# A change to a kernel

A Trainium2 kernel in raw Bass. Each change is traced through the code before it is run; then its result is given, and at the end why.

## The inputs

From the reference program:

~~~python
D_MODEL = 1024
BATCH = 1
SEQ = 512
DEPTH = 2
CTX_LEN = 256
GRID_W = 64
HA = 8
DH_A = 64
DV_A = 2 * DH_A
D_A = HA * DV_A
ROPE_BASE = 10000.0
Q_BLOCK = 128
F_GROUPS = 4
F_GROUP_W = 128
D_F = F_GROUPS * F_GROUP_W
HC = 8
HS_C = 64
D_C = HC * HS_C
LORA_W = 64
LORA_A = 64
LORA_G = 128
D_CS = 2 * D_C + 2 * LORA_W + 2 * LORA_A
D_CO = D_C + LORA_G
N_BRANCH = 3
D_FF = 2816
CONV_W = 3
LN_EPS = 1e-5
GN_EPS = HS_C * 1e-5
HEAD_NORM_EPS = 1e-5
IN_GROUPS = (('q', HA * 2 * DH_A), ('k', HA * 2 * DH_A), ('v', D_A), ('f', D_F),
             ('cs', D_CS), ('co', D_CO), ('gate', N_BRANCH * D_MODEL))
D_IN = 2 * HA * 2 * DH_A + D_A + D_F + D_CS + D_CO + N_BRANCH * D_MODEL
kernel_name = 'hybrid_diffattn_fnet_rwkv7_prefix_block'
_drawn_inputs = setup_inputs
def setup_inputs(seed: int = 0) -> dict:
    key = jax.random.key(seed)
    ks = iter(jax.random.split(key, 40))
    f32 = jnp.float32
    L, D = DEPTH, D_MODEL
    beta = (8.0 * DEPTH) ** -0.25
    def nrm(shape, scale):
        return scale * jax.random.normal(next(ks), shape, f32)
    def unif(shape, lo, hi):
        return jax.random.uniform(next(ks), shape, f32, lo, hi)
    return {
        'x': nrm((BATCH, SEQ, D), 1.0),
        'c': nrm((BATCH, D), 1.0),
        'ctx': nrm((BATCH, CTX_LEN, D), 1.0),
        'c_ctx': nrm((D,), 1.0),
        'ada_w': nrm((L, D, 6 * D), 0.5 * D ** -0.5),
        'ada_b': nrm((L, 6 * D), 0.01),
        'w_in': nrm((L, D, D_IN), D ** -0.5),
        'lam_qk': nrm((L, 4, DH_A), 0.1),
        'subln_g': 1.0 + nrm((L, DV_A), 0.02),
        'tshift_mu': unif((L, 2, D_CS + D_CO), 0.0, 0.5),
        'rw_w0': unif((L, 2, D_C), -5.0, 0.0),
        'rw_w2': nrm((L, 2, LORA_W, D_C), 0.5 * LORA_W ** -0.5),
        'rw_a0': nrm((L, 2, D_C), 0.5),
        'rw_a2': nrm((L, 2, LORA_A, D_C), 0.5 * LORA_A ** -0.5),
        'rw_g2': nrm((L, LORA_G, D_C), LORA_G ** -0.5),
        'rw_kk': 1.0 + nrm((L, D_C), 0.1),
        'rw_ka': 1.0 + nrm((L, D_C), 0.1),
        'rw_rk': nrm((L, HC, HS_C), 0.1),
        'rw_lnw': 1.0 + nrm((L, D_C), 0.02),
        'rw_lnb': nrm((L, D_C), 0.02),
        'w_pa': nrm((L, D_A, D), D_A ** -0.5),
        'w_pf': nrm((L, D_F, D), D_F ** -0.5),
        'w_pc': nrm((L, D_C, D), D_C ** -0.5),
        'w_o': nrm((L, D, D), beta * D ** -0.5),
        'ln1_g': 1.0 + nrm((L, D), 0.02),
        'ln1_b': nrm((L, D), 0.02),
        'ffn_up': nrm((L, D, 2 * D_FF), D ** -0.5),
        'ffn_conv': nrm((L, CONV_W, D_FF), CONV_W ** -0.5),
        'ffn_conv_b': nrm((L, D_FF), 0.02),
        'ffn_down': nrm((L, D_FF, D), beta * D_FF ** -0.5),
        'ln2_g': 1.0 + nrm((L, D), 0.02),
        'ln2_b': nrm((L, D), 0.02),
    }
def setup_inputs(seed=0):
    import zlib
    import numpy as np
    out = dict(_drawn_inputs(seed))
    spreads = {}
    factors = {'ctx': 3.386,
     'ada_b': 8.0,
     'lam_qk': 8.0,
     'subln_g': 43.045,
     'rw_w2': 8.0,
     'rw_a0': 6.398,
     'rw_a2': 7.756,
     'rw_kk': 8.0,
     'rw_ka': 6.442,
     'rw_rk': 3.454,
     'rw_lnw': 64.0,
     'rw_lnb': 52.939,
     'ffn_conv_b': 21.412}
    for name, (base, spread) in spreads.items():
        noise = np.random.default_rng([zlib.crc32(name.encode()), seed]).standard_normal(out[name].shape)
        drawn = base * np.exp(spread * noise) if base else spread * noise
        out[name] = __import__('jax').numpy.asarray(drawn.astype(out[name].dtype))
    for name, factor in factors.items():
        out[name] = (out[name] * factor).astype(out[name].dtype)
    return out
~~~

## The kernel

This version passes the check below. Parts that the changes do not touch are left out, as marked.

~~~python
import math
from contextlib import ExitStack, contextmanager
import numpy as np
import concourse.bass as bass
from concourse import mybir
F32 = mybir.dt.float32
I32 = mybir.dt.int32
F32R = mybir.dt.float32r
ALU = mybir.AluOpType
ACT = mybir.ActivationFunctionType
AX = mybir.AxisListType
P = 128
D_MODEL, SEQ, CTX_LEN, DEPTH, GRID_W = 1024, 512, 256, 2, 64
TOK = SEQ + CTX_LEN
KT = D_MODEL // P
# ... lines 16 to 22 left out
CTILES = D_C // P
# ... lines 24 to 35 left out
C = 64
GCOL = CTILES * P
# ... lines 38 to 45 left out
def tables():
# ... lines 47 to 54 left out
    m = [row == col, row > col, row < col, row >= col, row <= col, low(1), low(1).T]
    t["masks"] = np.ascontiguousarray(np.concatenate([np.stack(m, 1)] * 2, 0).astype(np.float32))
    lv = [low(b) for b in LEVELS[1:]] + [low(b).T for b in LEVELS[1:]]
# ... lines 58 to 73 left out
        both = np.stack([np.cos(at) * s, -np.sin(at) * s])
# ... lines 75 to 79 left out
    def sem(name):
        if name not in sems:
            sems[name] = nc.alloc_semaphore(nc.get_next_instruction_name() + "_" + name)
        return sems[name]
# ... lines 84 to 93 left out
def program(nc, A, out):
    with ExitStack() as top:
        def sb(scope, name, shape, dt=F32):
            return scope.enter_context(nc.sbuf_tensor(nc.get_next_instruction_name() + "_" + name, shape, dt))
        ps = top.enter_context(nc.psum_tensor("ps", [P, 4096], F32))
        bank = lambda b, n=512, o=0: ps[:, b * 512 + o:b * 512 + o + n]
# ... lines 100 to 114 left out
        with ExitStack() as sc, stage(nc) as (block, sem):
            rows = [sb(sc, f"rows{i}", [P, P]) for i in range(2 * DEPTH)]
# ... lines 117 to 121 left out
            for l in range(DEPTH):
                ra, rb = rows[2 * l], rows[2 * l + 1]
# ... lines 124 to 150 left out
            def _(pe):
                pe.wait_ge(sem("rows_in"), 16 * len(row_src))
                pe.wait_ge(sem("const_in"), 48)
                for i, src in enumerate(rows):
# ... lines 155 to 181 left out
        def modulation(l):
            with ExitStack() as sc, stage(nc) as (block, sem):
# ... lines 184 to 197 left out
                def _(act):
                    act.activation(sg[:, :, :], raw, ACT.Sigmoid).then_inc(sem("sig"), 1)
                    for n in range(NC):
                        act.wait_ge(sem("w_used"), n + 1)
                        act.activation(row[:, n, :], ps[0:2, (n % 4) * 512:(n % 4 + 1) * 512], ACT.Copy).then_inc(sem("row"), 1)
# ... lines 203 to 214 left out
                def _(pe):
                    pe.wait_ge(sem("silu"), 1)
                    for n in range(NC):
# ... lines 218 to 220 left out
                        for k in range(KT):
                            m = pe.matmul(ps[0:2, (n % 4) * 512:(n % 4 + 1) * 512], cc[:, k, :], w[:, n % SL, k, :],
# ... lines 223 to 228 left out
        def norm(l, i_shift, i_scale, nt, h):
            lat, ctx = LT, nt - LT
            n_tok = nt * P
            with ExitStack() as sc, stage(nc) as (block, sem):
# ... lines 233 to 262 left out
                def _(pe):
                    pe.wait_ge(sem("xn"), nt)
                    for j in range(KT):
# ... lines 266 to 269 left out
                        m.then_inc(sem("T"), 1)
                @block.scalar
                def _(act):
                    act.wait_ge(sem("var"), 1)
                    act.activation(rs[:, 0:nt], rs[:, 0:nt], ACT.Sqrt).then_inc(sem("std"), 1)
                    for j in range(KT):
                        act.wait_ge(sem("T"), j + 1)
# ... lines 277 to 296 left out
        def split_hi(act, sem, rings, n, kt=KT):
# ... lines 298 to 302 left out
        def split_lo(eng, sem, rings, n, kt=KT):
# ... lines 304 to 319 left out
        def rwkv_inputs(l, h, last):
            with ExitStack() as s2, stage(nc) as (block, sem):
# ... lines 322 to 328 left out
                p_of = lambda t: ps[:, (t % 4) * 1024:(t % 4) * 1024 + TOK]
# ... lines 330 to 421 left out
        def rwkv_scan(l, s2, h, last):
# ... lines 423 to 431 left out
            W1T, Btm, Ktm, Vtm, QB, QK = (two(n) for n in ("W1T", "Btm", "Ktm", "Vtm", "QB", "QK"))
            spare = x[:, :, :].rearrange("p t d -> p (t d)")
            Kttm, NAT, T, TT, Y, MT = ([spare[:, (2 * i + d) * GCOL:(2 * i + d + 1) * GCOL] for d in range(2)] for i in range(6))
            MV, U, W2s = Y, T, NAT
            sg, Lr, EN, a, Bh, Bp = (two(n) for n in ("sg", "Lr", "EN", "a", "Bh", "Bp"))
            L, Lx = sb(s2, "L", G), sb(s2, "Lx", G)
            g3 = lambda ap: ap.rearrange("p (t c) -> p t c", t=CTILES)
            g8 = lambda ap: ap.rearrange("p (g c) -> p g c", c=C)
            kI, vI, rI, kkI = (two(n) for n in ("k_in", "v_in", "r_in", "kk_in"))
            kd, Kt, Rt = kI, kkI, rI
            loraI = sb(s2, "lora_in", [P, 2, 2, P])
            rings = weight_rings(s2, 3, 2)
            res = sb(s2, "result", [P, 2, TOK])
            w_src = A["w_in"][l].rearrange("(k p) n -> p k n", p=P)
            cols = lambda name, d: pa[l][:, PA[name] + 4 * d:PA[name] + 4 * d + 4]
            with stage(nc) as (block, sem):
                @block.sync
                def _(sp):
                    sp.dma_start(masks[:, :, :], A["masks"]).then_inc(sem("in"), 16)
                    sp.dma_start(lvm[:, :, :], A["lvmasks"]).then_inc(sem("in"), 16)
                    sp.wait_ge(sem("zero"), 1)
                    for d in range(2):
                        sp.dma_start(w2[64 * d:64 * d + 64, d, :], A["rw_w2"][l, d]).then_inc(sem("in"), 16)
                        sp.dma_start(a2[64 * d:64 * d + 64, d, :], A["rw_a2"][l, d]).then_inc(sem("in"), 16)
                    sp.wait_ge(sem("in"), 96)
                @block.gpsimd
                def _(pool):
                    pool.memset(w2[:, :, :], 0.0)
                    pool.memset(a2[:, :, :], 0.0).then_inc(sem("zero"), 1)
                    pool.memset(S[0][:, :], 0.0)
                @block.vector
                def _(dve):
                    dve.memset(reset[:, :, :], 1.0).then_inc(sem("one"), 1)
                    dve.wait_ge(sem("one"), 1)
                    dve.memset(g8(reset[:, 0, :])[:, :, 0:1], 0.0)
                    dve.memset(g8(reset[:, 1, :])[:, :, C - 1:C], 0.0)
            def groups(base, n, want_y, fillers):
                slots = [(j + i, c + i * P, per, LAT if last and j not in (J_V, J_K) else BOTH)
                         for j, c, per in fillers for i in range(per)]
                pieces = [(s, w) for s, (_, _, _, widths) in enumerate(slots) for w in widths]
                ends = [sum(p <= s for p, _ in pieces) for s in range(len(slots))]
                parts = []
                for i, (s, w) in enumerate(pieces):
                    parts += [(i, s, w, range(0, 4)), (i, s, w, range(4, 8))] if w == BOTH[0] else [(i, s, w, range(8))]
                lv = 3 if len(parts) > 22 else 2
                counts = [("z", 3), ("prod0", 2), ("prod1", 1)] + [(f"level{n}", lv) for n in range(5)]
                counts += [(p, 1) for p in ("W2", "U0", "S0", "U1", "YR0")] + [("end", len(parts))]
                span, first = {}, 0
# ... lines 480 to 486 stand in the diff
                    chunk_of = lambda d, q: q if d == 0 else 1 - q
                    HT = [(hh, t) for t in range(CTILES) for hh in range(2)]
                    hc = lambda hh, t: (hh * CTILES + t) * C
                    tc = lambda t, i: t * P + i * C
                    rows = lambda i: slice(64 * i, 64 * i + 64)
                    @block.sync
                    def _(sp):
                        def load(s):
                            _, c, per, _ = slots[s]
                            load_weights(sp, sem, rings, s, w_src[:, :, bass.ds(g * (per * P) + c, P)])
                        def load_in(d, name, dst, src):
                            sp.dma_start(dst, src).then_inc(sem(f"{name}{d}"), 16)
                        for d in range(2):
                            load_in(d, "lora", loraI[:, d, :, :], raw_d[:, R_W:R_A + 1, bass.ds(at[d], P)])
                        for d in range(2):
                            load_in(d, "k", g3(kI[d][:, :]), raw_of(R_K, d))
                            load_in(d, "kk", g3(kkI[d][:, :]), raw_of(R_KK, d))
                            load(d)
                            if want_y:
                                load_in(d, "r", g3(rI[d][:, :]), raw_of(R_R, d))
                            load_in(d, "v", g3(vI[d][:, :]), raw_of(R_V, d))
                        load(2)
                        for s, (j, _, per, widths) in enumerate(slots):
                            if s + 3 < len(slots):
                                load(s + 3)
                            w = sum(w for _, w in widths)
                            sp.wait_ge(sem("result"), ends[s])
                            sp.dma_start(proj_d[bass.ds(g * per + j, 1), :, 0:w].rearrange("j p n -> p (j n)"),
                                         res[:, s % 2, 0:w]).then_inc(sem(f"stored{s % 2}"), 16)
                        if want_y:
                            for d in range(2):
                                sp.wait_ge(sem("Ysum"), d + 1)
                                sp.dma_start(y_d[:, d, :, bass.ds(at[d], P)], g3(sg[d][:, :])).then_inc(sem("y_out"), 16)
                            sp.wait_ge(sem("y_out"), 32)
                            for d in range(2):
                                sp.wait_ge(sem(f"rk_out{d}"), 16)
                        for s in range(len(slots) - 2, len(slots)):
                            sp.wait_ge(sem(f"stored{s % 2}"), 16 * (s // 2 + 1))
                    @block.gpsimd
                    def _(pool):
                        def split(s):
                            pool.wait_ge(sem(f"w_in{s % 3}"), 16 * (s // 3 + 1))
                            pool.tensor_copy(rings[1][:, s % 2, :, :], rings[0][:, s % 3, :, :]).then_inc(sem("w_hi"), 1)
                            split_lo(pool, sem, rings, s)
                        split(0)
                        split(1)
                        for s in range(2, len(slots)):
                            pool.wait_ge(sem("piece"), ends[s - 2])
                            split(s)
                    @block.tensor
                    def _(pe):
                        def fill(point, i0=0, n=None):
                            a0, a1 = span[point]
                            for i, s, (c0, n_c), ks in parts[a0 + i0:a1 if n is None else min(a0 + i0 + n, a1)]:
                                if ks[0] == 0:
                                    pe.wait_ge(sem("w_lo"), s + 1)
                                    if i >= 2:
                                        pe.wait_ge(sem("result"), i - 1)
                                whi, wlo = slot(rings, s)
                                for k in ks:
                                    for v, (w, hv) in enumerate(((whi, h[0]), (whi, h[1]), (wlo, h[0]))):
                                        m = pe.matmul(bank(6 + i % 2, n_c), w[:, k, :], hv[:, k, c0:c0 + n_c],
                                                      start=k == 0 and v == 0, stop=k == KT - 1 and v == 2)
                                if ks[-1] == KT - 1:
                                    m.then_inc(sem("piece"), 1)
                        for d in range(2):
                            pe.wait_ge(sem(f"lora{d}"), 16)
                            for i, w in enumerate((w2, a2)):
                                for t in range(CTILES):
                                    m = pe.matmul(bank((4, 0)[d] + i, P, t * P), w[:, d, t * P:(t + 1) * P], loraI[:, d, i, :],
                                                  start=True, stop=True)
                            m.then_inc(sem("z"), 1)
                        fill("z")
                        for d in range(2):
                            pe.wait_ge(sem("fm"), n_fm * (d + 1))
                            if d:
# ... lines 563 to 584 stand in the diff
                            for b, src in ((0, Kt[d]), (1, Bp[d]), (2, Lr[d]), (3, vI[d])):
                                for t in range(CTILES):
                                    m = pe.transpose(bank(b, P, t * P), src[:, t * P:(t + 1) * P], ident[:, :])
                                m.then_inc(sem("tmm"), 1)
                        def diag(b, stat, mov, name):
                            for hh, t in HT:
                                for i in range(2):
                                    c0 = hc(hh, t)
# ... lines 593 to 609 stand in the diff
                                for i in range(2):
                                    m = pe.matmul(ps[rows(i), d * 512 + hc(hh, t):d * 512 + hc(hh, t) + C],
                                                  MT[d][rows(i), hc(hh, t):hc(hh, t) + C],
                                                  Vtm[d][rows(i), tc(t, hh):tc(t, hh) + C], start=True, stop=True)
                            m.then_inc(sem("MVmm"), 1)
                        for d in range(2):
                            pe.wait_ge(sem(f"T{d}"), 6)
                        for d in range(2):
                            if d:
                                pe.wait_ge(sem("W1"), d)
                            for t in range(CTILES):
                                for i in range(2):
                                    for hh in range(2):
                                        m = pe.matmul(ps[rows(hh), (2 + i) * 512 + t * C:(2 + i) * 512 + (t + 1) * C],
                                                      Kttm[d][rows(i), tc(t, hh):tc(t, hh) + C],
                                                      TT[d][rows(i), hc(hh, t):hc(hh, t) + C], start=True, stop=True)
                            m.then_inc(sem("W1mm"), 1)
                        for d in range(2):
                            pe.wait_ge(sem("MV"), d + 1)
                            diag(4 + d, TT[d], MV[d], "W2mm")
                        fill("W2")
                        for q in range(2):
                            if q == 0:
                                pe.wait_ge(sem("W1"), 2)
                                pe.wait_ge(sem("W2"), 4)
                            else:
                                pe.wait_ge(sem("S"), 1)
                            for t in range(CTILES):
                                for d in range(2):
                                    i = chunk_of(d, q)
                                    for hh in range(2):
                                        m = pe.matmul(ps[rows(i), hh * 512 + t * C:hh * 512 + (t + 1) * C],
# ... lines 642 to 658 stand in the diff
                        if want_y:
                            for d in range(2):
                                for t in range(CTILES):
                                    for i in range(2):
                                        q = chunk_of(d, i)
                                        for hh in range(2):
                                            m = pe.matmul(ps[rows(hh), (4 + d) * 512 + tc(t, i):(4 + d) * 512 + tc(t, i) + C],
                                                          S[q][rows(hh), (d * CTILES + t) * C:(d * CTILES + t + 1) * C],
                                                          Rt[d][rows(hh), tc(t, i):tc(t, i) + C], start=True, stop=True)
                                m.then_inc(sem("YRmm"), 1)
                                if d == 0:
# ... lines 670 to 684 stand in the diff
                        fill("end")
                    @block.scalar
                    def _(act):
                        def copy_pieces(*points):
                            for p in points:
                                for i, s, (c0, n_c), ks in parts[span[p][0]:span[p][1]]:
                                    if ks[-1] == KT - 1:
                                        if s >= 2:
                                            act.wait_ge(sem(f"stored{s % 2}"), 16 * (s // 2))
                                        act.wait_ge(sem("piece"), i + 1)
                                        act.activation(res[:, s % 2, c0:c0 + n_c], bank(6 + i % 2, n_c), ACT.Copy).then_inc(sem("result"), 1)
                        for d in range(2):
                            act.wait_ge(sem("z"), d + 1)
                            for b, name, dst in (((4, 0)[d], "w0", sg), ((5, 1)[d], "a0", a)):
                                for t in range(CTILES):
                                    m = act.activation(dst[d][:, t * P:(t + 1) * P], bank(b, P, t * P), ACT.Sigmoid,
                                                       bias=cols(name, d)[:, t:t + 1])
                            m.then_inc(sem("sig"), 1)
                        for d in range(2):
                            act.wait_ge(sem("sums"), 3 * d + 3)
                            act.activation(Lx[:, :], Lx[:, :], ACT.Exp, scale=-DECAY).then_inc(sem("exp"), 1)
                            act.activation(EN[d][:, :], L[:, :], ACT.Exp, scale=DECAY).then_inc(sem("exp"), 1)
                            last_t = C - 1 if d == 0 else 0
                            for q in range(2):
                                i = chunk_of(d, q)
                                act.activation(PC[:, q, d, :], g3(L[:, :])[:, :, i * C + last_t], ACT.Exp, scale=-DECAY)
                            act.activation(Lr[d][:, :], Lr[d][:, :], ACT.Exp, scale=-DECAY).then_inc(sem("exp"), 1)
                            act.wait_ge(sem("exp"), 4 * d + 3)
                            act.activation(L[:, :], L[:, :], ACT.Exp, scale=-DECAY).then_inc(sem("exp"), 1)
                        copy_pieces("z")
                        for d in range(2):
                            for n_tm, (b, dst) in enumerate(((0, Kttm), (1, Btm), (2, Ktm), (3, Vtm))):
                                act.wait_ge(sem("tmm"), 4 * d + n_tm + 1)
                                act.activation(dst[d][:, :], bank(b), ACT.Copy).then_inc(sem("tm"), 1)
                            if want_y:
                                act.wait_ge(sem("rk"), d + 1)
                                act.dma_start(rk_d[:, d, :, bass.ds(at[d], P)], g3(Y[d][:, :])).then_inc(sem(f"rk_out{d}"), 16)
                            copy_pieces(f"prod{d}")
                        for n_lv in range(5):
                            for d in range(2):
                                act.wait_ge(sem(f"Ymm{d}"), n_lv + 1)
                                if n_lv:
                                    act.wait_ge(sem(f"offT{d}"), n_lv)
                                elif want_y:
                                    act.wait_ge(sem(f"rk_out{d}"), 16)
                                act.activation(Y[d][:, :], bank(4 + d), ACT.Copy).then_inc(sem(f"Y{d}"), 1)
# ... lines 731 to 734 left out
                        for d in range(2):
                            act.wait_ge(sem("W2mm"), d + 1)
                            for q in range(2):
                                r = rows(chunk_of(d, q))
                                act.activation(W2s[q][r, :], ps[r, (4 + d) * 512:(5 + d) * 512], ACT.Copy).then_inc(sem("W2"), 1)
                        copy_pieces("W2", "U0", "S0")
                        if want_y:
                            for d in range(2):
                                act.wait_ge(sem("YRmm"), d + 1)
                                act.activation(sg[d][:, :], bank(4 + d), ACT.Copy).then_inc(sem("YR"), 1)
                        copy_pieces("U1", "YR0", "end")
                    @block.vector
                    def _(dve):
                        for d in range(2):
                            rev = slice(None, None, -1) if d else slice(None)
                            tl = 0 if d else C - 1
                            dve.wait_ge(sem("sig"), d + 1)
                            if d:
                                dve.wait_ge(sem("fm"), n_fm * d)
                                dve.wait_ge(sem("exp"), 4 * d)
                            dve.tensor_tensor_scan(L[:, rev], reset[:, d, rev], sg[d][:, rev], 0.0, ALU.mult, ALU.add).then_inc(sem("sums"), 1)
                            dve.wait_ge(sem("sums"), 3 * d + 1)
                            dve.tensor_tensor(Lx[:, :], L[:, :], sg[d][:, :], ALU.subtract).then_inc(sem("sums"), 1)
                            dve.tensor_tensor(g8(Lr[d][:, :]), g8(L[:, :])[:, :, tl:tl + 1].to_broadcast([P, 8, C]), g8(L[:, :]),
                                              ALU.subtract).then_inc(sem("sums"), 1)
                            dve.scalar_tensor_tensor(g3(Bp[d][:, :]), g3(a[d][:, :]), -1.0, bc(pa[l][:, PA["ka"]:PA["ka"] + 4], P, 2),
                                                     ALU.add, ALU.mult).then_inc(sem("kd"), 1)
                            dve.wait_ge(sem("kd"), 2 * d + 1)
                            dve.wait_ge(sem(f"k{d}"), 16)
                            dve.scalar_tensor_tensor(kd[d][:, :], Bp[d][:, :], 1.0, kI[d][:, :], ALU.add, ALU.mult).then_inc(sem("kd"), 1)
                            dve.wait_ge(sem(f"kk{d}"), 16)
                            dve.scalar_tensor_tensor(a[d][:, :], kkI[d][:, :], -1.0, a[d][:, :], ALU.mult, ALU.mult).then_inc(sem("b"), 1)
                            dve.wait_ge(sem("exp"), 4 * d + 1)
                            dve.wait_ge(sem("b"), d + 1)
                            dve.tensor_tensor(Kt[d][:, :], kkI[d][:, :], Lx[:, :], ALU.mult).then_inc(sem("fm"), 1)
                            dve.wait_ge(sem("exp"), 4 * d + 2)
                            dve.tensor_tensor(Bh[d][:, :], a[d][:, :], EN[d][:, :], ALU.mult).then_inc(sem("fm"), 1)
                            dve.wait_ge(sem("kd"), 2 * d + 2)
                            dve.tensor_tensor(EN[d][:, :], kd[d][:, :], EN[d][:, :], ALU.mult).then_inc(sem("fm"), 1)
                            dve.wait_ge(sem("exp"), 4 * d + 3)
                            dve.tensor_tensor(Bp[d][:, :], a[d][:, :], Lr[d][:, :], ALU.mult).then_inc(sem("fm"), 1)
                            dve.tensor_tensor(Lr[d][:, :], kd[d][:, :], Lr[d][:, :], ALU.mult).then_inc(sem("fm"), 1)
                            if want_y:
                                dve.wait_ge(sem("exp"), 4 * d + 4)
                                dve.wait_ge(sem(f"r{d}"), 16)
                                dve.tensor_tensor(Y[d][:, :], rI[d][:, :], kd[d][:, :], ALU.mult).then_inc(sem("rk"), 1)
                                dve.wait_ge(sem("rk"), d + 1)
                                dve.tensor_tensor(Rt[d][:, :], rI[d][:, :], L[:, :], ALU.mult).then_inc(sem("fm"), 1)
                        for d in range(2):
                            pv = lambda b, o: ps[:, b * 512:(b + 2) * 512].rearrange("p (h c) -> p h c", h=2)[:, :, o:o + 256]\
                                .rearrange("p h (t c) -> p h t c", t=CTILES)
                            o4 = lambda ap: ap.rearrange("p (h t c) -> p h t c", h=2, t=CTILES)
                            mk = lambda m: masks[:, m, :].unsqueeze(1).unsqueeze(1).to_broadcast([P, 2, CTILES, C])
                            strict, incl = ((M_UP, M_UPI), (M_LO, M_LOI))[d]
                            lo1, up1 = ((M_LO1, M_UP1), (M_UP1, M_LO1))[d]
# ... lines 790 to 806 stand in the diff
                                lo, up = (n_lv, 5 + n_lv) if d == 0 else (5 + n_lv, n_lv)
                                lm = lambda m: lvm[:, m, :].unsqueeze(1).to_broadcast([P, 8, C])
                                if n_lv < 4:
                                    dve.wait_ge(sem(f"off{d}"), n_lv + 1)
                                    dve.copy_predicated(g8(T[d][:, :]), lm(lo), g8(bank(d)))
                                dve.wait_ge(sem(f"offT{d}"), n_lv + 1)
                                dve.copy_predicated(g8(TT[d][:, :]), lm(up), g8(bank(2 + d))).then_inc(sem(f"T{d}"), 1)
                        for d in range(2):
                            dve.wait_ge(sem("W1mm"), d + 1)
                            dve.tensor_copy(W1T[d][:, :].rearrange("p (t i c) -> p i t c", t=CTILES, i=2),
                                            ps[:, 1024:2048].rearrange("p (i c) -> p i c", i=2)[:, :, 0:256]
                                            .rearrange("p i (t c) -> p i t c", t=CTILES)).then_inc(sem("W1"), 1)
                        half = lambda b: ps[:, b * 512:(b + 2) * 512].rearrange("p (b c) -> p b c", b=2)[:, :, 0:256]
                        for q in range(2):
                            if q:
                                dve.wait_ge(sem("S"), q)
                            else:
                                dve.wait_ge(sem("exp"), 8)
                            dve.tensor_tensor(S[q + 1][:, :].rearrange("p (g v) -> p g v", v=C),
                                              S[q][:, :].rearrange("p (g v) -> p g v", v=C),
                                              bc(PC[:, q].rearrange("p d t -> p (d t)"), C, 2), ALU.mult).then_inc(sem("SP"), 1)
                            dve.wait_ge(sem("Umm"), q + 1)
                            if q == 0:
                                dve.wait_ge(sem("W2"), 4)
                            dve.tensor_tensor(U[q][:, :].rearrange("p (b c) -> p b c", b=2), half(0),
                                              W2s[q][:, :].rearrange("p (b c) -> p b c", b=2), ALU.add).then_inc(sem("U"), 1)
                            dve.wait_ge(sem("Smm"), q + 1)
                            dve.wait_ge(sem("SP"), q + 1)
                            s_n = S[q + 1][:, :].rearrange("p (b c) -> p b c", b=2)
                            dve.tensor_tensor(s_n, s_n, half(2), ALU.add).then_inc(sem("S"), 1)
                        if want_y:
                            for d in range(2):
                                dve.wait_ge(sem("YUmm"), d + 1)
                                dve.wait_ge(sem("YR"), d + 1)
                                y = sg[d][:, :].rearrange("p (t i c) -> p t i c", t=CTILES, i=2)
                                dve.tensor_tensor(y, y, half(2 * d).rearrange("p i (t c) -> p t i c", t=CTILES), ALU.add).then_inc(sem("Ysum"), 1)
                            dve.wait_ge(sem("YRmm"), 2)
                        else:
                            dve.wait_ge(sem("Umm"), 2)
                        dve.wait_ge(sem("S"), 2)
                        dve.tensor_copy(S[0][:, :], S[2][:, :])
            groups(SEQ, CTX_LEN // P, not last, FILLERS[0])
            groups(0, SEQ // P, True, FILLERS[1])
        def rwkv_output(l, oc, last):
            seqs = LAT if last else BOTH
            n_tok = SEQ if last else TOK
            with ExitStack() as sc, stage(nc) as (block, sem):
# ... lines 854 to 860 left out
                pr = lambda i: ps[:, i * 1024:i * 1024 + n_tok]
# ... lines 862 to 880 left out
                def _(pe):
                    pe.wait_ge(sem("g2"), 32)
                    for t in range(CTILES):
                        def by(dst, stat, mov, name):
                            for at, n in seqs:
                                m = pe.matmul(dst[:, at:at + n], stat, mov[:, at:at + n], start=True, stop=True)
# ... lines 887 to 929 left out
        def attention(l, oa, last):
# ... lines 931 to 941 left out
            buf = lambda who, w: ps[:, (place[who] % 3) * 1024:(place[who] % 3) * 1024 + w]
            with ExitStack() as sc, stage(nc) as (block, sem):
# ... lines 944 to 956 left out
                diag = sb(sc, "diag", [P, 3, P])
# ... lines 958 to 980 left out
                def _(pe):
# ... lines 982 to 1003 left out
                    def turn(n):
                        j, u = units[n]
                        pe.wait_ge(sem("a"), n + 1)
                        pe.wait_ge(sem("diag"), n + 1)
                        if n:
                            pe.wait_ge(sem("o_read"), n)
                        for i in range(len(k_tiles(u))):
                            m = pe.matmul(ps[:, 3072 + i * P:3072 + (i + 1) * P], E[:, n % 3, 1, i * P:(i + 1) * P], diag[:, n % 3, :],
# ... lines 1012 to 1030 left out
                def _(act):
# ... lines 1032 to 1048 left out
                    for n, (j, u) in enumerate(units):
# ... lines 1050 to 1053 left out
                        act.activation(at[:, n % 2, 0:w], ps[:, 3072:3072 + w], ACT.Copy).then_inc(sem("aT"), 1)
# ... lines 1055 to 1076 left out
                def _(dve):
# ... lines 1078 to 1094 left out
                    def combine(n):
# ... lines 1096 to 1106 left out
                        dve.tensor_scalar(diag[:, n % 3, :], ident[:, :], s[:, 0:1], None, ALU.mult).then_inc(sem("diag"), 1)
# ... lines 1108 to 1122 left out
            with ExitStack() as sc, stage(nc) as (block, sem):
                sq = sb(sc, "osq", [P, 2, TOK])
                rr = sb(sc, "orr", [P, 2, TOK])
                p_of = lambda j: ps[:, (j % 2) * 1024:(j % 2) * 1024 + q_tok]
# ... lines 1127 to 1161 left out
        def fourier(l, of, last):
# ... lines 1163 to 1165 left out
            with ExitStack() as sc, stage(nc) as (block, sem):
# ... lines 1167 to 1178 left out
                def _(pe):
                    pe.wait_ge(sem("f"), 16)
                    pe.wait_ge(sem("dft"), 48)
                    for j in range(F_GROUPS):
                        for t in range(nt):
                            if j and t % 2 == 0:
                                pe.wait_ge(sem("z"), 3 * (j - 1) + t // 2 + 1 if nt == 6 else 2 * (j - 1) + t // 2 + 1)
                            m = pe.matmul(ps[:, 1024 + t * 256:1280 + t * 256], f[:, j, t * P:(t + 1) * P], dw[:, :],
# ... lines 1187 to 1209 left out
                def _(act):
                    for j in range(F_GROUPS):
                        act.wait_ge(sem("ofmm"), j + 1)
                        act.activation(of[:, j, 0:n_tok], ps[:, 3072:3072 + n_tok], ACT.Copy).then_inc(sem("of"), 1)
        def merge(l, b, w_name, o, kt, y, last):
            seqs = LAT if last else BOTH
            n_tok = SEQ if last else TOK
            with ExitStack() as sc, stage(nc) as (block, sem):
# ... lines 1218 to 1222 left out
                p_of = lambda j: ps[:, (j % 4) * 1024:(j % 4) * 1024 + n_tok]
# ... lines 1224 to 1272 left out
        def gate_rows(sc, i_mod, streams):
            g = sb(sc, "gate_row", [P, 2, D_MODEL])
            with ExitStack() as s2, stage(nc) as (block, sem):
                diag = sb(s2, "diag", [P, 2 * KT, P])
                @block.vector
                def _(dve):
                    for s in range(streams):
                        for j in range(KT):
                            m = dve.tensor_scalar(diag[:, s * KT + j, :], ident[:, :], mod[:, 8 * i_mod + j, s:s + 1], None, ALU.mult)
                        m.then_inc(sem("diag"), 1)
                @block.tensor
                def _(pe):
                    for s in range(streams):
                        pe.wait_ge(sem("diag"), s + 1)
                        for j in range(0, KT, 4):
                            m = pe.matmul(bank(2 * s + j // 4), ones[:, :], diag[:, s * KT + j:s * KT + j + 4, :].rearrange("p a b -> p (a b)"),
# ... lines 1289 to 1291 left out
                def _(act):
                    for s in range(streams):
                        act.wait_ge(sem("row"), s + 1)
                        act.activation(g[:, s, :], ps[:, s * 1024:(s + 1) * 1024], ACT.Copy)
            return g
        def out_proj(l, y, last):
            nt = LT if last else NT
            with ExitStack() as sc:
                gate = gate_rows(sc, 2, 1 if last else 2)
                with stage(nc) as (block, sem):
# ... lines 1302 to 1322 left out
                    norm_tail(block, sem, sc, nt, lambda t: ps[:, (t % 4) * 1024:(t % 4) * 1024 + 1024], gate, tmp, lg, lb, "x_back")
# ... lines 1324 to 1369 left out
        def ffn(l, hf, h, last):
# ... lines 1371 to 1373 left out
            with ExitStack() as s2, stage(nc) as (block, sem):
# ... lines 1375 to 1377 left out
                p_of = lambda s: ps[:, (s % 4) * 1024:(s % 4) * 1024 + n_tok]
# ... lines 1379 to 1566 left out
~~~

## The check

Each version is built for the chip and then run in the instruction-level simulator with its race detector on. The run must end, and the outputs must be finite and agree with the reference within bounds. A version can fail by a data race, a semaphore race, a deadlock, NaN or inf, wrong values, a read of memory that it has not written, or a refusal by the build. The simulator fills memory that was never written with NaN and refuses most reads of bytes that still belong to an earlier tile.

## Change 1, to the kernel above

~~~diff
--- before.py
+++ after.py
@@ -480,7 +480,7 @@
                 for p, n_parts in counts:
                     span[p] = (first, min(first + n_parts, len(parts)))
                     first = span[p][1]
-                n_fm, n_pr = (6, 5) if want_y else (5, 3)
+                n_fm, n_pr = (6, 6) if want_y else (5, 4)
                 with nc.Fori(0, n) as g, stage(nc) as (block, sem):
                     at = (base + g * P, base + (n - 1) * P - g * P)
                     raw_of = lambda r, d: raw_d[:, r:r + CTILES, bass.ds(at[d], P)]
@@ -563,22 +563,24 @@
                                 pe.wait_ge(sem("tm"), 4 * d)
                             else:
                                 pe.wait_ge(sem("sig"), 2)
-                            def product(b, o, stat, mov):
+                            def product(b, o, stat, mov, other=0):
                                 for t in range(CTILES):
                                     for i in range(2):
                                         for hh in range(2):
-                                            m = pe.matmul(ps[rows(i), (b + hh) * 512 + o + t * C:(b + hh) * 512 + o + (t + 1) * C],
+                                            m = pe.matmul(ps[rows(i ^ other), (b + hh) * 512 + o + t * C:(b + hh) * 512 + o + (t + 1) * C],
                                                           stat[rows(hh), tc(t, i):tc(t, i) + C], mov[rows(hh), tc(t, i):tc(t, i) + C],
                                                           start=True, stop=True)
                                 m.then_inc(sem("pmm"), 1)
-                            product(0, 0, Bh[d], Kt[d])
-                            product(0, 256, Kt[d], Bh[d])
+                            product(0, 0, Bh[d], Kt[d], 1)
+                            product(0, 256, Kt[d], Bh[d], 1)
                             product(2, 0, EN[d], Kt[d])
                             if want_y:
                                 product(2, 256, Bh[d], Rt[d])
-                                if d:
-                                    pe.wait_ge(sem("prod"), n_pr * d)
+                            if d:
+                                pe.wait_ge(sem("prod"), n_pr * d)
+                            if want_y:
                                 product(4, 0, EN[d], Rt[d])
+                            product(4, 256, Bh[d], Kt[d])
                             fill(f"prod{d}")
                             pe.wait_ge(sem(f"v{d}"), 16)
                             pe.wait_ge(sem("prod"), n_pr * (d + 1))
@@ -593,17 +595,35 @@
                                     m = pe.matmul(ps[rows(i), b * 512 + c0:b * 512 + c0 + C], stat[rows(i), c0:c0 + C],
                                                   mov[rows(i), c0:c0 + C], start=True, stop=True)
                             m.then_inc(sem(name), 1)
+                        def across(d):
+                            for hh, t in HT:
+                                for i in range(2):
+                                    c0 = hc(hh, t)
+                                    m = pe.matmul(ps[rows(i), (4 + d) * 512 + c0:(4 + d) * 512 + c0 + C], NAT[d][rows(1 - i), c0:c0 + C],
+                                                  T[d][rows(1 - i), c0:c0 + C], start=True, stop=True)
+                            m.then_inc(sem(f"Ymm{d}"), 1)
+                        def both_off(d):
+                            for hh, t in HT:
+                                for i in range(2):
+                                    c0 = hc(hh, t)
+                                    m = pe.matmul(ps[rows(1 - i), d * 512 + c0:d * 512 + c0 + C], TT[d][rows(i), c0:c0 + C],
+                                                  Y[d][rows(i), c0:c0 + C], start=True, stop=True)
+                                    mT = pe.matmul(ps[rows(i), (2 + d) * 512 + c0:(2 + d) * 512 + c0 + C], Y[d][rows(i), c0:c0 + C],
+                                                   TT[d][rows(i), c0:c0 + C], start=True, stop=True)
+                            m.then_inc(sem(f"off{d}"), 1)
+                            mT.then_inc(sem(f"offT{d}"), 1)
                         pe.wait_ge(sem("tm"), 8)
                         for n_lv in range(5):
                             for d in range(2):
                                 pe.wait_ge(sem(f"T{d}"), n_lv + 1)
-                                diag(4 + d, NAT[d], T[d], f"Ymm{d}")
+                                across(d)
                             fill(f"level{n_lv}", 0, lv - 2)
                             for d in range(2):
                                 pe.wait_ge(sem(f"Y{d}"), n_lv + 1)
                                 if n_lv < 4:
-                                    diag(0 + d, TT[d], Y[d], f"off{d}")
-                                diag(2 + d, Y[d], TT[d], f"offT{d}")
+                                    both_off(d)
+                                else:
+                                    diag(2 + d, Y[d], TT[d], f"offT{d}")
                                 fill(f"level{n_lv}", lv - 2 + d, 1)
                         for d in range(2):
                             for hh, t in HT:
@@ -642,17 +662,23 @@
                                                       W1T[d][rows(hh), tc(t, i):tc(t, i) + C],
                                                       S[q][rows(hh), (d * CTILES + t) * C:(d * CTILES + t + 1) * C], start=True, stop=True)
                             m.then_inc(sem("Umm"), 1)
+                            state = lambda d, hh, t: ps[rows(hh), (2 + d) * 512 + t * C:(2 + d) * 512 + (t + 1) * C]
+                            for t in range(CTILES):
+                                for d in range(2):
+                                    i = chunk_of(d, q)
+                                    for hh in range(2):
+                                        pe.matmul(state(d, hh, t), Ktm[d][rows(i), tc(t, hh):tc(t, hh) + C],
+                                                  Vtm[d][rows(i), tc(t, hh):tc(t, hh) + C], start=t == 0, stop=False,
+                                                  skip_group_check=True)
                             fill(f"U{q}")
                             pe.wait_ge(sem("U"), q + 1)
                             for t in range(CTILES):
                                 for d in range(2):
                                     i = chunk_of(d, q)
                                     for hh in range(2):
-                                        o = ps[rows(hh), (2 + d) * 512 + t * C:(2 + d) * 512 + (t + 1) * C]
-                                        pe.matmul(o, Btm[d][rows(i), tc(t, hh):tc(t, hh) + C],
-                                                  U[q][rows(i), hc(hh, t):hc(hh, t) + C], start=True, stop=False)
-                                        m = pe.matmul(o, Ktm[d][rows(i), tc(t, hh):tc(t, hh) + C],
-                                                      Vtm[d][rows(i), tc(t, hh):tc(t, hh) + C], start=False, stop=True)
+                                        m = pe.matmul(state(d, hh, t), Btm[d][rows(i), tc(t, hh):tc(t, hh) + C],
+                                                      U[q][rows(i), hc(hh, t):hc(hh, t) + C], start=False, stop=True,
+                                                      skip_group_check=True)
                             m.then_inc(sem("Smm"), 1)
                             if q == 0:
                                 fill("S0")
@@ -670,15 +696,20 @@
                                     fill("YR0")
                                 if d:
                                     pe.wait_ge(sem("S"), 2)
+                                out = lambda i, hh, t: ps[rows(hh), (2 * d + i) * 512 + t * C:(2 * d + i) * 512 + (t + 1) * C]
+                                for t in range(CTILES):
+                                    for i in range(2):
+                                        for hh in range(2):
+                                            c0 = hc(hh, t)
+                                            pe.matmul(out(i, hh, t), Vtm[d][rows(i), tc(t, hh):tc(t, hh) + C], QK[d][rows(i), c0:c0 + C],
+                                                      start=t == 0, stop=False, skip_group_check=True)
                                 for t in range(CTILES):
                                     for i in range(2):
                                         q = chunk_of(d, i)
                                         for hh in range(2):
-                                            o = ps[rows(hh), (2 * d + i) * 512 + t * C:(2 * d + i) * 512 + (t + 1) * C]
                                             c0 = hc(hh, t)
-                                            pe.matmul(o, U[q][rows(i), c0:c0 + C], QB[d][rows(i), c0:c0 + C], start=True, stop=False)
-                                            m = pe.matmul(o, Vtm[d][rows(i), tc(t, hh):tc(t, hh) + C],
-                                                          QK[d][rows(i), c0:c0 + C], start=False, stop=True)
+                                            m = pe.matmul(out(i, hh, t), U[q][rows(i), c0:c0 + C], QB[d][rows(i), c0:c0 + C],
+                                                          start=False, stop=True, skip_group_check=True)
                                 m.then_inc(sem("YUmm"), 1)
                         if not want_y:
                             fill("YR0")
@@ -790,17 +821,17 @@
                             dve.wait_ge(sem("pmm"), n_pr * d + 2)
                             dve.tensor_tensor(o4(NAT[d][:, :]), pv(0, 0), mk(strict), ALU.mult).then_inc(sem("prod"), 1)
                             dve.tensor_tensor(o4(T[d][:, :]), pv(0, 256), mk(lo1), ALU.mult).then_inc(sem("prod"), 1)
-                            dve.wait_ge(sem("pmm"), n_pr * d + min(n_pr, 4))
+                            dve.wait_ge(sem("pmm"), n_pr * d + (4 if want_y else 3))
                             dve.tensor_tensor(o4(MT[d][:, :]), pv(2, 0), mk(strict), ALU.mult).then_inc(sem("prod"), 1)
                             if want_y:
                                 dve.tensor_tensor(o4(QB[d][:, :]), pv(2, 256), mk(incl), ALU.mult).then_inc(sem("prod"), 1)
-                                dve.wait_ge(sem("pmm"), n_pr * d + 5)
+                                dve.wait_ge(sem("pmm"), n_pr * (d + 1))
                                 dve.tensor_tensor(o4(QK[d][:, :]), pv(4, 0), mk(incl), ALU.mult).then_inc(sem("prod"), 1)
+                            dve.wait_ge(sem("pmm"), n_pr * (d + 1))
+                            dve.tensor_tensor(o4(TT[d][:, :]), pv(4, 256), mk(up1), ALU.mult).then_inc(sem("prod"), 1)
                             m8 = lambda m: masks[:, m, :].unsqueeze(1).to_broadcast([P, 8, C])
-                            dve.wait_ge(sem("prod"), n_pr * d + 2)
+                            dve.wait_ge(sem("prod"), n_pr * (d + 1))
                             dve.tensor_tensor(g8(T[d][:, :]), g8(T[d][:, :]), m8(M_ID), ALU.add)
-                            dve.tensor_tensor(g8(TT[d][:, :]), g8(NAT[d][:, :]), m8(up1), ALU.mult).then_inc(sem("TT1"), 1)
-                            dve.wait_ge(sem("TT1"), d + 1)
                             dve.tensor_tensor(g8(TT[d][:, :]), g8(TT[d][:, :]), m8(M_ID), ALU.add).then_inc(sem(f"T{d}"), 1)
                         for n_lv in range(5):
                             for d in range(2):
~~~

### Trace

**Step 1. Hunks in order.**
- n_pr goes from 5/3 to 6/4.
- `product` gains `other`. The two bank 0/1 products land in `rows(i ^ 1)`. `product(4, 256, Bh[d], Kt[d])` is added in banks 4 and 5, and the `prod` wait now also applies without want_y.
- `across` and `both_off` replace `diag` for Ymm and for off/offT at levels 0 to 3.
- The state matmuls (banks 2, 3) are split: the Ktm·Vtm half moves before the wait on `U`, with `start=t == 0`.
- The Y matmuls (banks 0 to 3) are split the same way.
- Vector: the pmm thresholds change, TT comes from PSUM `pv(4, 256)`, and TT1 disappears.

**Step 2. Do the pmm and prod counts balance?**
With want_y, PE raises pmm for (0,0), (0,256), (2,0), (2,256), (4,0), (4,256), which is 6. Without it, (0,0), (0,256), (2,0), (4,256) make 4. Vector raises prod for NAT, T, MT, QB, QK, TT, also 6, or for NAT, T, MT, TT, 4.
For d=1 with want_y the thresholds are 8, 10, 12, 12; without it they are 6, 7, 8. Each equals the product that the read needs: MT and QB read banks 2 and 3 after the fourth product, or the third when QB is absent. No remaining printed line names TT1. Counts agree.

**Step 3. Can the added product in banks 4 and 5 overwrite live data or collide?**
At d=0, the z results for d=0 sat in banks 4 and 5. `pe.wait_ge(sem("sig"), 2)` comes after both scalar reads. QK is read from bank 4/5 columns 0:256 while (4,256) writes the same banks, unless the wait covers both. It does: `dve.wait_ge(sem("pmm"), n_pr * (d + 1))` stands before QK.
At d=1, PE waits for prod ≥ n_pr, so the d=0 reads have ended. That value was already required before the d=0 transposes, so the moved wait adds no new dependency and no cycle.
`across(0)` later writes bank 4, and Vector's d=1 TT read covers banks 4 and 5 together. PE passed prod ≥ 2·n_pr before the d=1 transposes, earlier on its own queue. Closed by that wait.

**Step 4. Do the swapped halves meet again correctly?**
NAT and T hold chunk i in rows(1−i). `across`, i=0: NAT rows 64:128 against T rows 64:128, output rows 0:64, so Y holds chunk 0 in rows 0:64. With i=1 the reverse holds.
`both_off`, i=0: TT rows 0:64 with Y rows 0:64 write bank d rows 64:128, exactly where T keeps chunk 0. offT writes bank 2+d rows 0:64, where TT keeps it. The masks are the same in both halves (`np.concatenate([np.stack(m, 1)] * 2, 0)`); lvm's construction is left out beyond the level list, and a per-chunk mask would need no half distinction.
TT was strict·up1·product and is now up1·product. `low(1).T` against the strict triangle: the body of `low` is left out, but a one-level off-diagonal mask lies inside the strict triangle by its use, so the values match. Both operands, Bh and Kt, are those of NAT.
Other printed readers of NAT and T: Vector's identity add on T, with a mask that is the same in both halves, and the aliases W2s and U, which overwrite both halves. Level 4 keeps `diag(2 + d, Y[d], TT[d], ...)`, all unswapped. MT, QB and QK are unswapped. Layout holds.

**Step 5. Row tiles on one PSUM bank.**
The Trainium skill, on PSUM, says TensorE writes from different row tiles of one tiling mode into one bank × quadrant collide; that different quadrants run clean it says of two different engines. `product`: row tile hh writes bank b+hh only. `across`: row tile 1−i writes only rows(i) of bank 4+d, so each quadrant sees one row tile. `both_off`: row tile i writes rows(1−i) of bank d and rows(i) of bank 2+d, again one per quadrant. Operand pairs share their start partitions, and the output starts at 0 or 64. No collision.

**Step 6. Semaphores of `both_off`.**
`m` is the last off matmul and `mT` the very last; each gets one increment, so off{d} reaches 4, and offT{d} reaches 5 with level 4. Matmuls complete in program order by the TensorE page, so off{d} covers all off matmuls. Vector then writes T and reads bank d while the final mT may still write bank 2+d: a different bank, and mT reads Y and TT, not T. The TT overwrite waits for offT. ScalarE's next Y write waits for offT{d} ≥ n_lv, after every reader of Y. `across` at level n+1 writes bank 4+d after T{d} ≥ n+2, which follows the scalar read signalled by Y{d}. Ordered.

**Step 7. Vector same-engine hazards.**
Raw TT is written with a prod increment, then `dve.wait_ge(sem("prod"), n_pr * (d + 1))` precedes both identity adds, so both T and TT have landed. The T add has no increment; T{d} is raised by the next Vector instruction, and the PSUM page describes VectorE's queue as strict FIFO. Earlier code signals groups through their last instruction as well, but the closing fact is the queue. One PSUM tensor per instruction is legal. Every element of `pv(4, 256)` is written: both row halves, both hh, four t.

**Step 8. State matmuls moved ahead of the U wait.**
For q=0, banks 2 and 3 last held W1; `pe.wait_ge(sem("W1"), 2)` closes their reads. For q=1, `sem("S") >= 1` follows Vector's read of half(2). Ktm and Vtm come under tm ≥ 8.
Bits: t=0, d=0, hh=0 starts and clears bank 2 rows 0:64; hh=1 clears rows 64:128; d=1 does the same in bank 3. At t=1 to 3, start is False on cleared bits, hence overwrite. The Btm pass adds once over each set column. No second start falls in a region before the sum ends; the fills use banks 6 and 7. Row tile i is constant per (d, q), so bank 2+d sees one row tile. Sum correct.

**Step 9. Y matmuls.**
Bank 2d+i takes row tile i only. Each (i, hh) has one start at t=0; t=3 overwrites cleared columns, then U·QB adds. For d=0, banks 0 and 1 were read by Vector for U[1], closed by `sem("U") >= 2`; for d=1, `sem("S") >= 2` comes before the first matmul. QK was finished under prod. `out` shadows the program's `out` only within this function, and its printed uses there are the matmuls. `q = chunk_of(d, i)` is still set in the second loop. Fine.

**Step 10. Builder argument.**
`skip_group_check=True` occurs in no printed passing line; the Trainium skill does not say anything about it. The late `m.then_inc` after another instruction is likewise an attachment to a kept object. Nothing printed refuses either.

**Step 11. Weighing.**
No fault followed from the steps. The riskiest new access is the early Ktm·Vtm write into banks 2 and 3, closed by `pe.wait_ge(sem("W1"), 2)` and `pe.wait_ge(sem("S"), 1)`, with the bit logic of `start=t == 0` giving the right sum. What remains is the left-out mask definitions and the builder's handling of the new argument. The forecast is that the version passes.

Verdict before the run: it passes the check (chance of passing: 87 in 100).

### Result

The version passed the check. It also gave the right result on a Trainium2 chip.

## Why change 1 passed

A near version failed with a data race:

~~~text
PsumBankConflict: PSUM bank conflict (core 0): DVE READ(ps) and the earlier PE WRITE(ps) both use PSUM bank 4, partitions 0-31, and nothing orders them: the earlier instruction is PE instruction #1081 and engine DVE is only synchronized with PE instructions through #1068.
Prior Instruction I-2357 :  PE Matmult out=[dt.float32@ps_set+2496:[[4096, 64], [1, 64]]] in=[dt.float32@I-1867_kk_in0_set+384:[[512, 64], [1, 64]], dt.float32@I-1855_Bh0_set+384:[[512, 64], [1, 64]]] start_tensor_calc=True stop_tensor_calc=True tile_size=(64, 64) tile_position=(0, 0) 
[cut]
~~~

From that version to this one:

~~~diff
--- before.py
+++ after.py
@@ -826,5 +826,5 @@
                             if want_y:
                                 dve.tensor_tensor(o4(QB[d][:, :]), pv(2, 256), mk(incl), ALU.mult).then_inc(sem("prod"), 1)
-                                dve.wait_ge(sem("pmm"), n_pr * d + 5)
+                                dve.wait_ge(sem("pmm"), n_pr * (d + 1))
                                 dve.tensor_tensor(o4(QK[d][:, :]), pv(4, 0), mk(incl), ALU.mult).then_inc(sem("prod"), 1)
                             dve.wait_ge(sem("pmm"), n_pr * (d + 1))
~~~

The change adds `product(4, 256, Bh[d], Kt[d])`, which writes columns 256 to 511 of banks 4 and 5 while QK is still to be read from columns 0 to 255 of the same banks. Disjoint columns do not help: by the skill page on PSUM, two engines on one bank and 32-partition quadrant collide at any address.

With `want_y`, `n_pr` is 6, and this product raises the sixth `pmm`. The line `dve.wait_ge(sem("pmm"), n_pr * (d + 1))` before QK therefore holds the Vector read until that product is complete.

The near version waited for `n_pr * d + 5`, which covers only `product(4, 0, EN[d], Rt[d])`. Its message fits: offset 2496 is 4 * 512 + 256 + 192, so bank 4, `t` = 3, and the operands `kk_in0` and `Bh0` are those of the sixth product. PE instruction #1081 is the 13th matmul after #1068, which matches `t` = 3, `i` = 0, `hh` = 0 if #1068 ends the fifth product. The Vector instruction is not named in full; likely it is the QK read, the one line whose wait differs.

The other direction, the `d` = 1 products over `d` = 0 reads, is kept by the `prod` waits.

The trace in hindsight. Step 3 decided it: it raised the shared bank, QK against (4,256), and closed it with `dve.wait_ge(sem("pmm"), n_pr * (d + 1))`, the very line the near version lacked. Step 2's thresholds recount to 8, 10, 12, 12 and 6, 7, 8. 

Step 11 ranked the early state matmuls as riskiest; the near run shows a violation only at step 3's place. Step 4 rested on the left-out body of `low` and the left-out layout of `lvm`. Step 7 closed the T add with a FIFO queue and the increment on the next Vector instruction. Step 10 left `skip_group_check=True` open; the build accepted it, and the simulator and the chip run both gave right results.

To carry over. When a new matmul product is placed in free columns of a PSUM bank and quadrant that another engine reads, check that the reader's wait counts the new product too, or that the product waits for that read, because conflicts go by bank and quadrant rather than by column.
